# A change to a kernel

A Trainium2 kernel in Tile. Each change is traced through the code before it is run; then its result is given, and at the end why.

## The inputs

From the reference program:

~~~python
D_MODEL = 1024
BATCH = 1
SEQ = 256
DEPTH = 1
M_HEADS = 4
M_HEAD_DIM = 128
M_WIDTH = M_HEADS * M_HEAD_DIM
M_CONV = 4
M_CHUNK = 64
A_HEADS = 8
A_HEAD_DIM = 64
A_WIDTH = A_HEADS * A_HEAD_DIM
MOBA_BLOCK = 256
MOBA_TOPK = 3
Q_BLOCK = 64
ROPE_THETA = 10000.0
D_FF = ((8 * D_MODEL + 3 * 256 - 1) // (3 * 256)) * 256
N_MOD = 6
IN_SPLITS = (M_WIDTH, M_WIDTH, M_WIDTH, M_WIDTH, M_HEADS, M_HEADS, A_WIDTH, A_WIDTH, A_WIDTH, D_MODEL, D_MODEL)
D_IN = 4 * M_WIDTH + 2 * M_HEADS + 3 * A_WIDTH + 2 * D_MODEL
F_GATE_OFFSET = 4 * M_WIDTH + M_HEADS
RMS_EPS = 1e-6
POOL_WINDOWS = (2, 4, 8, 16)
N_POOL_GROUPS = len(POOL_WINDOWS)
POOL_GROUP_DIM = D_MODEL // 8
POOL_WIDTH = N_POOL_GROUPS * POOL_GROUP_DIM
SSD_WIDTH = D_MODEL
SSD_HEAD_DIM = 64
SSD_HEADS = SSD_WIDTH // SSD_HEAD_DIM
SSD_GROUPS = 2
HEADS_PER_GROUP = SSD_HEADS // SSD_GROUPS
SSD_STATE = 128
SSD_CONV = 4
SSD_CHUNK = 128
CONV_DIM = SSD_WIDTH + 2 * SSD_GROUPS * SSD_STATE
PEER_HEADS = 8
D_KEY = 256
def setup_inputs(seed=0):
    out = dict(first_inputs(seed))
    for name, value in second_inputs(seed + 1).items():
        if name != "x":
            out[name + "_2"] = value
    return out
def setup_inputs(seed=0):
    import zlib
    import numpy as np
    out = dict(_drawn_inputs(seed))
    spreads = {}
    factors = {'ada_b': 2.704,
     'norm1_g': 8.0,
     'norm2_g': 7.099,
     'conv_b': 64.0,
     'm_norm_g': 8.0,
     'norm_mix_2': 6.003,
     'norm_ffn_2': 22.064,
     'pool_b_2': 8.0,
     'pool_scale_2': 3.61,
     'conv_b_2': 21.836,
     'd_skip_2': 200.0,
     'ssd_norm_2': 36.118,
     'norm_final_2': 25.711}
    for name, (base, spread) in spreads.items():
        noise = np.random.default_rng([zlib.crc32(name.encode()), seed]).standard_normal(out[name].shape)
        drawn = base * np.exp(spread * noise) if base else spread * noise
        out[name] = jnp.asarray(drawn.astype(out[name].dtype))
    for name, factor in factors.items():
        out[name] = (out[name] * factor).astype(out[name].dtype)
    return out
~~~

## The kernel

This version passes the check below. Parts that the changes do not touch are left out, as marked.

~~~python
from contextlib import ExitStack
import numpy as np
import concourse.bass as bass
import concourse.tile as tile
from concourse import mybir
from concourse._compat import with_exitstack
F32 = mybir.dt.float32
F32R = mybir.dt.float32r
BF = mybir.dt.bfloat16
F16 = mybir.dt.float16
I32 = mybir.dt.int32
U32 = mybir.dt.uint32
AF = mybir.ActivationFunctionType
OP = mybir.AluOpType
AX = mybir.AxisListType
P = 128
T = 256
TE = T + 2
D = 1024
KD = 8
NF = 22
BIG = 1.0e30
TWO_PI = 6.283185307179586
MAGIC = 12582912.0
PI_F = 3.1415925
GSC = 32768.0
PRM = [
    ("ab1", 48), ("ab2", 48), ("n1", 8), ("n2", 8), ("nf", 8), ("nmix", 8), ("nffn", 8), ("nfin", 8),
    ("ssdn", 8), ("bmq", 4), ("bmk", 4), ("bmo", 4), ("baq", 4), ("bak", 4), ("bga", 8), ("bgb", 8),
    ("cw1", 32), ("cb1", 8), ("mng", 4), ("cw2", 48), ("cb2", 12), ("poolb", 4), ("pools", 4), ("dsk", 8),
    ("bif", 1), ("dtb", 1), ("alog", 1),
]
PO = {}
# ... lines 34 to 37 left out
NPRM = _o
CST = [("ident", 128), ("iota", 128), ("invf", 1), ("half_pi", 1)]
CS1 = [("mA", 256), ("tri", 128), ("selr", 512), ("sel4", 512), ("selt", 128), ("rotT", 128)]
CS3 = [("mB", 128), ("invc", 64)]
CO = {}
NCST = []
for _t, _l in enumerate((CST, CS1, CS3)):
    _o = 0
    for _n, _w in _l:
        CO[_n] = (_t, _o, _w)
        _o += _w
    NCST.append(_o)
MIX = [0, 1, 2, 3, 4, 5, 6, 8, 9, 10, 11, 7]
WO2 = [(a, f) for f in MIX for a in range(3)] + [(a, f) for a in range(3, 8) for f in MIX]
@with_exitstack
def two_block_kernel(ctx, tc, I, out, dbg=None):
    nc = tc.nc
    V, S, G, PE = nc.vector, nc.scalar, nc.gpsimd, nc.tensor
    const = ctx.enter_context(tc.tile_pool(name="const", bufs=1))
    ppool = ctx.enter_context(tc.tile_pool(name="pp", bufs=3, space=bass.MemoryType.PSUM))
    spool = ctx.enter_context(tc.tile_pool(name="sp", bufs=5, space=bass.MemoryType.PSUM))
    rawp = ctx.enter_context(tc.tile_pool(name="raw", bufs=4))
    hip = ctx.enter_context(tc.tile_pool(name="hi", bufs=3))
    lop = ctx.enter_context(tc.tile_pool(name="lo", bufs=3))
    hpool = ctx.enter_context(tc.tile_pool(name="hp", bufs=1))
    front = ctx.enter_context(ExitStack())
    smallp = front.enter_context(tc.tile_pool(name="small", bufs=2))
    adap = front.enter_context(tc.tile_pool(name="ada", bufs=2))
    ring = [0]
    def rawt():
        ring[0] += 1
        if ring[0] % 3 == 0 and "back" not in cur:
            return adap.tile([P, 1024], F32, name="ada")
        return rawp.tile([P, 1024], F32, name="raw")
    cur = {}
    tab = {"pre": None, "ops": []}
    def after(ins, prev):
        tc.add_manual_dep(ins.ins, prev.ins.name, mybir.DependencyInfo(
            mybir.DependencyClass.NoSync, mybir.DependencyReason.DATA), reason="issue order")
    def table(name):
        p = S.preload_act_table_set(name)
        for o in tab["ops"] or [tab["pre"]]:
            if o is not None:
                after(p, o)
        tab["pre"], tab["ops"] = p, []
    def lnexp():
        table("natural_log_exp_and_others")
    def silu_set():
        table("silu_and_others")
    def act(*a, **k):
        i = S.activation(*a, **k)
        after(i, tab["pre"])
        tab["ops"].append(i)
        return i
    def pp():
        return ppool.tile([P, 512], F32, name="pp")
    def sp():
        return spool.tile([P, 512], F32, name="sp")
    prm = const.tile([P, NPRM], F32, name="prm")
    cst = [const.tile([P, NCST[0]], F32, name="cst"), None, None]
    xT = const.tile([P, KD, T], F32, name="xT")
    hH = hpool.tile([P, KD, TE], F32R, name="hH")
    hL = hpool.tile([P, KD, TE], F32R, name="hL")
    cur["crow1"] = crow = smallp.tile([P, D], F32, name="crow", bufs=1)
    mod = const.tile([P, 96], F32, name="mod")
    gs = const.tile([P, 4, KD], F32, name="gs")
    ones = const.tile([P, P], F32, name="ones")
    def dma(dst, src):
        tc.keep_in_program_order(nc.sync.dma_start(dst, src))
    p1 = ExitStack()
    q1 = p1.enter_context(tc.tile_pool(name="q1", bufs=1))
    smo = q1.tile([P, 4, T], F32, name="smo")
    vm = q1.tile([P, 2, 512], F32, name="vm")
# ... lines 111 to 115 left out
    eps = const.tile([P, 1], F32, name="eps")
    V.memset(eps, 1e-6)
    eps2 = const.tile([P, 1], F32, name="eps2")
    V.memset(eps2, 1e-12)
    def pc(n, i=0, w=1):
        o, _ = PO[n]
        return prm[:, o + i:o + i + w]
    def cs_(n):
        t, o, w = CO[n]
        return cst[t][:, o:o + w]
# ... lines 126 to 128 left out
    def ada_list(w, ms, kind="g"):
        return [(kind[(i * KD + k) % len(kind)], I["ada%d" % w][m, k], (w, m, k)) for i, m in enumerate(ms) for k in range(KD)]
    def w_items(name, n, mix=(), lo=0, at=None):
        at = at or {}
        for j, a in enumerate(mix):
            at.setdefault(lo + (j * (n - lo)) // len(mix), []).append(a)
        for i in range(n):
            items.append(("w", I[name][i], None))
            items.extend(at.get(i, []))
    late = []
    def front_ada(k):
        if k < KD:
            items.append(("d", I["ada1"][1, k], (1, 1, k)))
            items.append(("d", I["ada1"][0, k], (1, 0, k)))
    for k in range(KD):
        front_ada(k)
        items.append(("w", I["wst"][k], None))
        items.append(("w", I["wst"][8 + k], None))
    items.append(("c", None, None))
    attn = ada_list(1, [2, 3, 4], "d")
    w_items("win", 28, attn[:22], 11)
    w_items("pmo", 8, attn[22:])
    w_items("wout", 8)
    ffn = ada_list(1, [5], "d") + [("c", None, None)] + ada_list(2, [0, 1, 2, 3, 4], "d")
    w_items("wgu", 44, ffn[3:30], 12, {6: ffn[:1], 8: ffn[1:2], 10: ffn[2:3]})
    w_items("wdn", 22, ffn[30:])
    w_items("win2", 24)
    w_items("wout2", 12)
    w_items("wq", 16)
    w_items("edn", 128)
    w_items("eup", 128, [("c", None, None)] + ada_list(2, [5], "d"), 68)
    LA = 2 if 1 else 3
    st = {"pos": 0, "prep": 0}
    held = {}
    def prep(pos):
# ... lines 164 to 167 left out
        while st["prep"] < min(upto, len(items)):
# ... lines 169 to 172 left out
            elif kind == "w":
                raw = rawt()
                dma(raw, ap)
                hi = hip.tile([P, 1024], F32R, name="hi")
                lo = lop.tile([P, 1024], F32R, name="lo")
                cur["hi"] = S.activation(hi, raw, AF.Copy)
                cur["n"] = cur.get("n", 0) + 1
                if cur.get("gp") and cur["n"] % cur["gp"] == 0:
                    G.tensor_tensor(lo, raw, hi.bitcast(F32), OP.subtract)
                else:
                    cur["lo"] = V.tensor_tensor(lo, raw, hi.bitcast(F32), OP.subtract)
                    if cur["n"] < 3:
                        paced(cur["lo"], "mt0")
                held[i] = (hi, lo)
            else:
                raw = rawt()
# ... lines 189 to 191 left out
    def do_ada(kind, raw, info):
# ... lines 193 to 198 left out
        def rest():
            if kind == "g":
                S.activation(raw, raw, AF.Copy, accum_out=mod[:, o:o + 1])
            if k == KD - 1 and (w, m) not in ((1, 0), (1, 1)):
                V.tensor_tensor(mod[:, o - 7:o + 1], mod[:, o - 7:o + 1], pc("ab%d" % w, m * 8, 8), OP.add)
        if kind == "d" or (w, m) == (1, 0):
            flush()
            rest()
        else:
            pending.append(rest)
    pending = []
    def flush():
        while pending:
            pending.pop(0)()
    def ada_run():
        while st["pos"] < len(items) and items[st["pos"]][0] != "w":
            i = st["pos"]
            prep(i)
            flush()
            if items[i][0] != "c":
                do_ada(items[i][0], held.pop(i), items[i][2])
            st["pos"] += 1
    def nxt():
        flush()
        ada_run()
        i = st["pos"]
        prep(i)
        st["pos"] += 1
        return held.pop(i)
    def mcol(w, m, k):
        o = (w - 1) * 48 + m * 8 + k
        return mod[:, o:o + 1]
    def mm3(ps, lh, ll, rh, rl, start, stop):
        m = PE.matmul(ps, lh, rh, start=start, stop=False)
        PE.matmul(ps, lh, rl, start=False, stop=False)
        PE.matmul(ps, ll, rh, start=False, stop=stop)
        return m
    cur["h"] = (hH, hL, T)
    def proj(ps):
        hi, lo = nxt()
        mH, mL, n = cur["h"]
        for k in range(KD):
            b = slice(k * P, (k + 1) * P)
            m = mm3(ps[:, :n], hi[:, b], lo[:, b], mH[:, k, :n], mL[:, k, :n], k == 0, k == KD - 1)
            if k == 0 and lag["wait"]:
                lag["wait"] -= 1
                if lag["wait"] == 0:
                    after(m, lag["mm"])
    lag = {"wait": 0}
    gens = []
    def paced(ins, to="lo"):
        after(ins, cur[to])
        return ins
    def tick():
        if gens:
            try:
                next(gens[0])
            except StopIteration:
                gens.pop(0)
    def drain_gens():
        while gens:
            tick()
    def rstd_of(ps, n, name, bias=None, pool=None):
        pool = pool or smallp
        l = pool.tile([P, T], F32, name="lnt", bufs=1)
        act(l, ps, AF.Ln, bias=eps if bias is None else bias, scale=1.0 / n)
        r = pool.tile([P, T], F32, name=name, bufs=1)
        act(r, l, AF.Exp, scale=-0.5)
        cur["lnt"] = l
        return r
    def sumsq_mm(ps, sq, k, n):
        PE.matmul(ps, ones, sq, start=(k == 0), stop=(k == n - 1))
    def square(src, scale=None):
        sq = smallp.tile([P, T], F32, name="sq", bufs=3)
        if scale is None:
            S.activation(sq, src, AF.Square)
        else:
            S.activation(sq, src, AF.Square, scale=scale)
        return sq
    def make_gs(i, w, msc, gname):
        V.scalar_tensor_tensor(gs[:, i], mod[:, (w - 1) * 48 + msc * 8:][:, :8], 1.0, pc(gname, 0, 8), OP.add, OP.mult)
    def mod_tile(dH, dL, rstd, i, w, msh, k, pool=None, dve=False):
        t = (pool or smallp).tile([P, T], F32, name="mt", bufs=3)
        g, b = gs[:, i, k:k + 1], mcol(w, msh, k)
        cur.setdefault("mt0", V.scalar_tensor_tensor(t, xT[:, k], g, rstd, OP.mult, OP.mult))
        if dve:
            V.tensor_scalar(dH[:, k, :T], t, b, None, op0=OP.add)
        else:
            S.activation(dH[:, k, :T], t, AF.Identity, bias=b)
        V.scalar_tensor_tensor(dL[:, k, :T], t, b, dH[:, k, :T].bitcast(F32), OP.add, OP.subtract)
    def modulate(dH, dL, rstd, i, w, msh, pool=None, dve=False):
        for k in range(KD):
            mod_tile(dH, dL, rstd, i, w, msh, k, pool, dve)
        cur["h"] = (dH, dL, T)
    def residual(emit, w, m, gi, wsh, msh, dH, dL, scale=None, plain=False, post=None, wait=2):
        acc = smallp.tile([P, T], F32, name="acc", bufs=1)
        accp = smallp.tile([P, T], F32, name="accp", bufs=1) if plain else None
# ... lines 296 to 299 left out
        for e in range(8):
# ... lines 301 to 304 left out
            if post is not None:
                src = smallp.tile([P, T], F32, name="mt", bufs=3)
# ... lines 307 to 333 left out
    def load_bias_row(dst, ap):
        dma(dst, bass.AP(tensor=ap.tensor, offset=ap.offset, ap=[[0, P], [1, D]]))
    with p1:
        w1 = p1.enter_context(tc.tile_pool(name="w1", bufs=2))
        cst[1] = q1.tile([P, NCST[1]], F32, name="cst1")
        posr = q1.tile([P, T], I32, name="posr")
        bv = q1.tile([P, D], F32, name="bv")
        wif = q1.tile([P, KD, 64], F32, name="wif")
        def late1():
            load_bias_row(bv, I["bv"])
            dma(cst[0], I["cst0"])
            pa = I["pos"]
            dma(posr, bass.AP(tensor=pa.tensor, offset=pa.offset, ap=[[0, P], [1, T]]))
            dma(wif, I["wif"])
            dma(cst[1], I["cst1"])
        late.insert(0, late1)
        sin_t = q1.tile([P, T], F32, name="sin_t")
        cos_t = q1.tile([P, T], F32, name="cos_t")
        nps = sp()
        sqs = [q1.tile([P, 512], F32, name="sx%d" % k, tag=("rt", "ro", "rin", "E")[k]) for k in range(4)]
# ... lines 354 to 364 left out
        nA = const.tile([16, 1], F32, name="nA")
        act(nA, pc("alog")[0:16], AF.Exp)
        accs = [sp() for _ in range(5)] + [pp()]
        mvs = [pp(), pp()]
        for k in range(KD):
            ada_run()
            mk = mod[:, :16].rearrange("p (m k) -> p m k", k=8)[:, :, k]
            V.tensor_tensor(mk, mk, prm[:, PO["ab1"][0]:][:, :16].rearrange("p (m k) -> p m k", k=8)[:, :, k], OP.add)
            V.scalar_tensor_tensor(gs[:, 0, k:k + 1], mod[:, 8 + k:9 + k], 1.0, pc("n1", k), OP.add, OP.mult)
            mod_tile(hH, hL, r1, 0, 1, 0, k)
            qh, ql = nxt()
            oh, ol = nxt()
            def mv():
                for th in range(2):
                    tb = slice(th * P, th * P + P)
                    mm3(mvs[th], hH[:, k, tb], hL[:, k, tb], oh[:, 512:], ol[:, 512:], k == 0, k == KD - 1)
# ... lines 381 to 384 left out
            for e in range(12):
                hi, lo = (qh, ql) if e < 8 else (oh, ol)
                b = slice((e % 8) * P, (e % 8 + 1) * P)
                o = accs[e // 2][:, (e % 2) * T:(e % 2 + 1) * T]
                PE.matmul(o, hi[:, b], hH[:, k, :T], start=(k == 0 and e % 2 == 0), stop=False, skip_group_check=True)
                PE.matmul(o, hi[:, b], hL[:, k, :T], start=False, stop=False, skip_group_check=True)
                PE.matmul(o, lo[:, b], hH[:, k, :T], start=False, stop=(k == KD - 1 and e % 2 == 1), skip_group_check=True)
            if k < KD - 1:
                mv()
        ada_run()
        wifH = q1.tile([P, KD, 64], F32R, name="wifH")
        wifL = q1.tile([P, KD, 64], F32R, name="wifL")
# ... lines 397 to 401 left out
        li = q1.tile([4, T], F32, name="li")
        fp = q1.tile([4, T], F32, name="fp")
        S.activation(li, gp[0:4, :T], AF.Identity, bias=pc("bif")[0:4])
        S.activation(fp, gp[32:36, :T], AF.Identity, bias=pc("bif")[32:36])
        grow = q1.tile([4, T], F32, name="grow")
        Mrow = q1.tile([4, T], F32, name="Mrow")
        thr = q1.tile([4, T], F32, name="thr")
        Frow = q1.tile([4, T], F32, name="Frow")
        t4 = q1.tile([4, T], F32, name="t4")
        l4 = q1.tile([4, T], F32, name="l4")
        S.activation(t4, fp, AF.Abs)
        act(t4, t4, AF.Exp, scale=-1.0)
        act(l4, t4, AF.Ln, bias=1.0)
        V.scalar_tensor_tensor(l4, fp, 0.0, l4, OP.min, OP.subtract)
        o4 = q1.tile([4, T], F32, name="o4")
# ... lines 417 to 422 left out
        trig = q1.tile([P, 4, T], F32, name="trig", tag="ro")
# ... lines 424 to 432 left out
        for bits in (5, 13, 21):
            c = np.floor(rest * 2.0 ** bits) / 2.0 ** bits
            parts.append(float(c))
            rest -= c
        parts.append(float(rest))
        for c in parts:
            V.scalar_tensor_tensor(ang, k2, -c, ang, OP.mult, OP.add)
# ... lines 440 to 442 left out
        S.activation(aab, ang, AF.Abs)
        act(cos_t, aab, AF.Sin, scale=-1.0, bias=cs_("half_pi"))
        zp = [q1.tile([P, 3 + T], F32, name="zp%d" % i) for i in range(4)]
        for z in zp:
            G.memset(z[:, 0:3], 0.0)
        qk = q1.tile([P, 8, T], F32, name="qk")
        def conv(z, wn, wi, acc):
            S.activation(acc, z[:, 0:T], AF.Copy, scale=pc(wn, wi * 4))
            for j in range(1, 4):
                V.scalar_tensor_tensor(acc, z[:, j:j + T], pc(wn, wi * 4 + j), acc, OP.mult, OP.add)
        for i in range(8):
            z = zp[i % 4]
            S.activation(z[:, 3:], accs[i // 2][:, (i % 2) * T:(i % 2 + 1) * T], AF.Identity,
                         bias=pc("bmq" if i < 4 else "bmk", i % 4))
            acc = w1.tile([P, T], F32, name="acc")
            conv(z, "cw1", i, acc)
            act(qk[:, i], acc, AF.Silu, bias=pc("cb1", i))
        for i in range(4):
            S.activation(smo[:, i], accs[4 + i // 2][:, (i % 2) * T:(i % 2 + 1) * T], AF.Identity, bias=pc("bmo", i))
        def vproj(dst, bo):
            pss = [pp(), pp()]
            for s in range(4):
                hi, lo = nxt()
                for kq in range(2):
                    k = 2 * s + kq
                    b = slice(kq * 512, kq * 512 + 512)
                    for th in range(2):
                        tb = slice(th * P, th * P + P)
                        mm3(pss[th], hH[:, k, tb], hL[:, k, tb], hi[:, b], lo[:, b], k == 0, k == KD - 1)
                tick()
            for th in range(2):
                V.tensor_tensor(dst[:, th], pss[th], bv[:, bo:bo + 512], OP.add)
        hm = q1.tile([P, 4, T], F32, name="hm")
        lnexp()
        def mlstm():
            gcp = sp()
            for sb in range(2):
                PE.matmul(gcp[:, sb * 4:sb * 4 + 4], grow[:, sb * P:(sb + 1) * P], ident[0:4, 0:4], start=True, stop=True)
            gcol = q1.tile([P, 2, 4], F32, name="gcol")
            V.tensor_copy(gcol, gcp[:, :8].rearrange("p (s h) -> p s h", s=2))
            E = q1.tile([P, 4, 384], F32, name="E")
            sel4 = cs_("sel4")
            for hp in range(2):
                mb = sp()
                for j in range(2):
                    h = 2 * hp + j
                    PE.matmul(mb[:, j * T:(j + 1) * T], sel4[0:4, h * P:(h + 1) * P], Mrow, start=True, stop=True)
                for j in range(2):
                    h = 2 * hp + j
                    V.scalar_tensor_tensor(E[:, h, 0:T], mb[:, j * T:(j + 1) * T], gcol[:, 0, h:h + 1], cs_("mA"),
                                           OP.subtract, OP.max)
                    V.scalar_tensor_tensor(E[:, h, T:384], mb[:, j * T + P:(j + 1) * T], gcol[:, 1, h:h + 1],
                                           cs_("mA")[:, :P], OP.subtract, OP.max)
                act(E[:, 2 * hp:2 * hp + 2], E[:, 2 * hp:2 * hp + 2], AF.Exp, scale=-1.0)
                yield
            for h in range(4):
                ss = sp()
# ... lines 500 to 502 left out
                if h % 2:
                    yield
            yield
            act(thr, t4, AF.Exp, scale=-1.0)
            dn = sp()
# ... lines 508 to 511 left out
            da = w1.tile([P, T], F32, name="da", bufs=1)
            S.activation(da, dn[:, :T], AF.Abs)
            V.tensor_tensor(da, da, dn[:, T:], OP.max)
            rd = w1.tile([P, T], F32, name="rd", bufs=1)
            V.reciprocal(rd, da)
            nps = []
            for hp in range(2):
                nm = sp()
                for j in range(2):
                    h = 2 * hp + j
                    PE.matmul(nm[:, j * T:(j + 1) * T], vm[:, 0, h * P:(h + 1) * P], E[:, h, 0:T], start=True, stop=False)
                    PE.matmul(nm[:, j * T + P:(j + 1) * T], vm[:, 1, h * P:(h + 1) * P], E[:, h, T:], start=False, stop=True)
                nps.append(nm)
            yield
            yield
            selr = cs_("selr")
            for hp in range(2):
                rb = sp()
                for j in range(2):
                    h = 2 * hp + j
                    PE.matmul(rb[:, j * T:(j + 1) * T], selr[:, h * P:(h + 1) * P], rd, start=True, stop=True)
                rs = w1.tile([P, 512], F32, name="rs", bufs=3)
                S.activation(rs, rb, AF.Copy)
                V.tensor_tensor(hm[:, 2 * hp:2 * hp + 2].rearrange("p a b -> p (a b)"), nps[hp], rs, OP.mult)
                yield
            for hp in range(2):
                hv = hm[:, 2 * hp:2 * hp + 2].rearrange("p a b -> p (a b)")
                sq = w1.tile([P, 512], F32, name="sq5", tag="rs", bufs=3)
                S.activation(sq, hv, AF.Square)
                ms = sp()
                PE.matmul(ms, ones, sq, start=True, stop=True)
                ln = w1.tile([P, 512], F32, name="ln5", tag="rs", bufs=3)
                act(ln, ms, AF.Ln, scale=1.0 / P, bias=eps)
                act(ln, ln, AF.Exp, scale=-0.5)
                V.tensor_tensor(hv, hv, ln, OP.mult)
                yield
        gens.append(mlstm())
        rin = q1.tile([P, 8, T], F32, name="rin")
        ro = q1.tile([P, 8, T], F32, name="ro")
        cb = cos_t[:, None, :].to_broadcast([P, 2, T])
        sb_ = sin_t[:, None, :].to_broadcast([P, 2, T])
        def rope(i):
            ps = sp()
            PE.matmul(ps, cs_("rotT"), rin[:, i:i + 2].rearrange("p a t -> p (a t)"), start=True, stop=True)
            rt = w1.tile([P, 2, T], F32, name="rot", tag="rs", bufs=3)
            V.tensor_tensor(ro[:, i:i + 2], rin[:, i:i + 2], cb, OP.mult)
            V.tensor_tensor(rt, ps.rearrange("p (a t) -> p a t", a=2), sb_, OP.mult)
            V.tensor_tensor(ro[:, i:i + 2], ro[:, i:i + 2], rt, OP.add)
        for i in range(8):
            ps = pp()
            proj(ps)
            S.activation(rin[:, i], ps[:, :T], AF.Identity, bias=pc("baq" if i < 4 else "bak", i % 4))
            tick()
            if i % 2 == 0 and i:
                rope(i - 2)
        rope(6)
        va = q1.tile([P, 2, 512], F32, name="va")
        vproj(va, 512)
        drain_gens()
        ya = q1.tile([P, 2, 4, T], F32R, name="ya", tag="qk")
        yaH, yaL = ya[:, 0], ya[:, 1]
        identr = q1.tile([P, P], F32R, name="identr")
        S.activation(identr, ident, AF.Copy)
        trir = q1.tile([P, P], F32R, name="trir")
        S.activation(trir, cs_("tri"), AF.Copy)
        def moba():
            P1 = q1.tile([P, 8, T], F32, name="P1", tag="rin")
            P0 = q1.tile([P, 8, P], F32, name="P0", tag="rt")
            nm = q1.tile([P, 16], F32, name="nm")
            sm = q1.tile([P, 16], F32, name="sm")
            for tt in (1, 0):
                ns = (tt + 1) * P
                for c in range(4):
                    if c % 2 == 0:
                        pair = [sp(), sp()]
                        for j in range(2):
                            r = 2 * (c // 2) + j
                            for i, ps in enumerate(pair):
                                rows = slice(64 * i, 64 * i + 64)
                                PE.matmul(ps[:, j * T:j * T + ns], ro[rows, r, tt * P:(tt + 1) * P], ro[rows, 4 + r, :ns],
                                          start=j == 0, stop=False, skip_group_check=True)
                        for ps in pair:
                            PE.matmul(ps.rearrange("p (g s) -> p g s", g=2)[:, :, tt * P:ns], identr,
                                      trir[:, None, :].to_broadcast([P, 2, P]), start=False, stop=True, skip_group_check=True)
                    ps = pair[c % 2]
                    c0 = tt * 8 + c * 2
                    V.tensor_reduce(nm[:, c0:c0 + 2], ps.rearrange("p (g s) -> p g s", g=2)[:, :, :ns], AX.X, OP.max)
                    V.tensor_scalar(nm[:, c0:c0 + 2], nm[:, c0:c0 + 2], -0.125, None, op0=OP.mult)
                    for j in range(2):
                        h = 4 * (c // 2) + 2 * j + c % 2
                        dst = P1[:, h] if tt else P0[:, h]
                        act(dst, ps[:, j * T:j * T + ns], AF.Exp, scale=0.125, bias=nm[:, c0 + j:c0 + j + 1],
                            accum_out=sm[:, c0 + j:c0 + j + 1])
                    if c % 2:
                        yield
            rc = q1.tile([P, 16], F32, name="rc")
            V.reciprocal(rc, sm)
            def norm(hp):
                for h in (2 * hp, 2 * hp + 1):
                    for tt, Pt in enumerate((P0, P1)):
                        c = tt * 8 + 4 * (h // 4) + 2 * (h % 2) + h // 2 % 2
                        V.tensor_scalar(Pt[:, h], Pt[:, h], rc[:, c:c + 1], None, op0=OP.mult)
            norm(0)
            yield
            for hp in range(4):
                ptile = w1.tile([P, 2, 384], F32, name="PT")
                for j in range(2):
                    h = 2 * hp + j
                    tp = sp()
                    PE.transpose(tp[:, 0:P], P0[:, h], ident)
                    PE.transpose(tp[:, P:T], P1[:, h, 0:P], ident)
                    PE.transpose(tp[:, T:384], P1[:, h, P:T], ident)
                    S.activation(ptile[:, j], tp[:, :384], AF.Copy)
                if hp < 3:
                    norm(hp + 1)
                yield
                yp = sp()
                for j in range(2):
                    h = 2 * hp + j
                    PE.matmul(yp[64 * j:64 * j + 64, 0:T], va[:, 0, h * 64:h * 64 + 64], ptile[:, j, 0:T], start=True, stop=False)
                    PE.matmul(yp[64 * j:64 * j + 64, P:T], va[:, 1, h * 64:h * 64 + 64], ptile[:, j, T:], start=False, stop=True)
                S.activation(yaH[:, hp], yp[:, :T], AF.Copy)
                V.tensor_tensor(yaL[:, hp], yp[:, :T], yaH[:, hp].bitcast(F32), OP.subtract)
        gens.append(moba())
        sg = q1.tile([P, 8, 2, T], F32, name="sg")
        ymH = q1.tile([P, 4, T], F32R, name="ymH", tag="vm")
        ymL = q1.tile([P, 4, T], F32R, name="ymL", tag="E")
        def gates(n):
            for h in range(4):
                paced(act(smo[:, h], smo[:, h], AF.Sigmoid), "hi")
                V.scalar_tensor_tensor(hm[:, h], hm[:, h], pc("mng", h), smo[:, h], OP.mult, OP.mult)
                S.activation(ymH[:, h], hm[:, h], AF.Copy)
                V.tensor_tensor(ymL[:, h], hm[:, h], ymH[:, h].bitcast(F32), OP.subtract)
                if h % 2:
                    yield
            for i in range(0, n, 2):
                v = sg[:, i:i + 2, 0]
                paced(act(v, v, AF.Sigmoid), "hi")
                yield
        direct = False
        for n in range(16):
            ab, i = n // 8, n % 8
            if n == 9:
                table("sigmoid_and_others")
                direct = True
                gens.append(gates(8))
            ps = pp()
            proj(ps)
            if direct:
                act(sg[:, i, ab], ps[:, :T], AF.Sigmoid, bias=pc("bgb", i))
            else:
                S.activation(sg[:, i, ab], ps[:, :T], AF.Identity, bias=pc("bga" if ab == 0 else "bgb", i))
            tick()
        drain_gens()
        act(sg[:, 0, 1], sg[:, 0, 1], AF.Sigmoid)
        ada_run()
        mgH = q1.tile([P, 8, T], F32R, name="mgH", tag="rin")
        mgL = q1.tile([P, 8, T], F32R, name="mgL", tag="ro")
        nfe = const.tile([P, KD], F32, name="nfe")
        V.tensor_tensor(nfe, pc("nf", 0, 8), pc("nf", 0, 8), OP.mult)
        V.tensor_scalar(nfe, nfe, 1e-6, None, op0=OP.add)
        for e in range(8):
            ps = pp()
            hi, lo = nxt()
            for j, (yH, yL) in enumerate(((ymH, ymL), (yaH, yaL))):
                for k in range(4):
                    b = slice((j * 4 + k) * P, (j * 4 + k + 1) * P)
                    mm3(ps[:, j * T:(j + 1) * T], hi[:, b], lo[:, b], yH[:, k], yL[:, k], k == 0, k == 3)
            V.tensor_tensor(sg[:, e].rearrange("p a b -> p (a b)"), sg[:, e].rearrange("p a b -> p (a b)"), ps, OP.mult)
            V.tensor_tensor(sg[:, e, 0], sg[:, e, 0], sg[:, e, 1], OP.add)
            S.activation(mgH[:, e], sg[:, e, 0], AF.Copy)
            V.tensor_tensor(mgL[:, e], sg[:, e, 0], mgH[:, e].bitcast(F32), OP.subtract)
        lnexp()
        act(nfe, nfe, AF.Ln)
# ... lines 686 to 690 left out
        o2, _ = residual(lambda ps, e: proj(ps), 1, 2, 1, 1, 3, hH, hL)
        r2 = rstd_of(o2[:, :T], D, "rstd")
    silu_set()
    with ExitStack() as p2:
        fpool = p2.enter_context(tc.tile_pool(name="ff", bufs=1))
        w2 = p2.enter_context(tc.tile_pool(name="w2", bufs=2))
        crow2 = fpool.tile([P, D], F32, name="crow2")
        def late2():
            load_bias_row(crow2, I["cr"][1:2])
            act(crow2, crow2, AF.Silu)
            cur["crow2"] = crow2
        late.append(late2)
        fH = fpool.tile([P, NF, T], F32R, name="fH")
        fL = fpool.tile([P, NF, T], F32R, name="fL")
        nH = fpool.tile([P, KD, T], F32R, name="nH")
        nL = fpool.tile([P, KD, T], F32R, name="nL")
        def prescaled(ps, rstd, name, pool):
            t = pool.tile([P, T], F32, name=name)
            c = pool.tile([P, 1], F32, name=name + "c")
            V.tensor_copy(c, ps[:, T:T + 1])
            V.tensor_tensor(t, ps[:, :T], rstd, OP.mult)
            return t, c
        for f in range(NF):
# ... lines 714 to 717 left out
            s_ = w2.tile([P, T], F32, name="fs")
            fv = w2.tile([P, T], F32, name="fv")
            if f < 4:
                t, c = prescaled(pg, r2, "tg", w2)
                act(s_, t, AF.Silu, bias=c)
                t, c = prescaled(pu, r2, "tu", w2)
                V.scalar_tensor_tensor(fv, t, c, s_, OP.add, OP.mult)
# ... lines 725 to 735 left out
        def down(ps, e):
            for f in range(NF):
                b = e * NF + f
                if b % 8 == 0:
                    cur["s"] = nxt()
                hi, lo = cur["s"]
                c = slice((b % 8) * P, (b % 8 + 1) * P)
                mm3(ps[:, :T], hi[:, c], lo[:, c], fH[:, f], fL[:, f], f == 0, f == NF - 1)
        ada_run()
        flush()
        make_gs(2, 2, 1, "nmix")
        V.tensor_tensor(gs[:, 2], gs[:, 2], pc("nf", 0, 8), OP.mult)
        o2, accp = residual(down, 1, 5, 2, 2, 0, hH, hL, scale=nfe, plain=True, wait=2)
        rb = rstd_of(o2[:, :T], D, "rstd", eps2)
# ... lines 750 to 754 left out
    with ExitStack() as p3:
        q3 = p3.enter_context(tc.tile_pool(name="q3", bufs=1))
        w3 = p3.enter_context(tc.tile_pool(name="w3", bufs=2))
        cst[2] = q3.tile([P, NCST[2]], F32, name="cst2")
        G.dma_start(cst[2], I["cst2"])
        wdt = q3.tile([P, KD, 16], F32, name="wdt")
        G.dma_start(wdt, I["wdt"])
        plw = q3.tile([P, 4, P], F32, name="plw")
        G.dma_start(plw, I["plw"])
        wdtH = q3.tile([P, KD, 16], F32R, name="wdtH")
        wdtL = q3.tile([P, KD, 16], F32R, name="wdtL")
        S.activation(wdtH, wdt, AF.Copy)
        V.tensor_tensor(wdtL, wdt, wdtH.bitcast(F32), OP.subtract)
        nH = q3.tile([P, KD, T], F32R, name="nH")
        nL = q3.tile([P, KD, T], F32R, name="nL")
        mixP = q3.tile([P, 4, 2, T], F32R, name="mixP")
        zp = [q3.tile([P, 3 + T], F32, name="yp%d" % i) for i in range(3)]
        for z in zp:
            G.memset(z[:, 0:3], 0.0)
        up = [q3.tile([P, 16 + T], F32, name="up%d" % i) for i in range(4)]
# ... lines 775 to 779 left out
        dt = q3.tile([16, T], F32, name="dt")
        da_ = q3.tile([16, T], F32, name="da_")
        ea = q3.tile([16, T], F32, name="ea")
        Arow32 = q3.tile([32, T], F32, name="Arow")
        V.memset(Arow32, 0.0)
        Arow = Arow32[0:16]
        dc = q3.tile([16, 1], F32, name="dc")
        V.tensor_tensor(dc, dp[0:16, T:T + 1], pc("dtb")[0:16], OP.add)
        V.tensor_tensor(dt, dp[0:16, :T], rb[0:16], OP.mult)
        S.activation(dt, dt, AF.Identity, bias=dc)
        S.activation(ea, dt, AF.Abs)
        act(ea, ea, AF.Exp, scale=-1.0)
        act(ea, ea, AF.Ln, bias=1.0)
        V.scalar_tensor_tensor(dt, dt, 0.0, ea, OP.max, OP.add)
        V.tensor_scalar(da_, dt, nA, -1.0, op0=OP.mult, op1=OP.mult)
        o16 = q3.tile([16, T], F32, name="o16", tag="ea")
        V.memset(o16, 1.0)
        V.tensor_tensor_scan(Arow, o16, da_, 0.0, OP.mult, OP.add)
        xc = q3.tile([P, 12, T], F32, name="xc")
        cols = q3.tile([P, 2, 2, 16], F32, name="cols")
        xtok = q3.tile([P, 2, D], F32, name="xtok")
        cbT = q3.tile([P, 2, 384], F32, name="cbT")
        ArS = q3.tile([P, 384], F32R, name="ArS")
        id16 = q3.tile([P, 16], F32R, name="id16")
# ... lines 804 to 807 left out
        identr = q3.tile([P, P], F32R, name="identr")
        S.activation(identr, ident, AF.Copy)
        trir = q3.tile([P, P], F32R, name="trir")
        S.activation(trir, cs_("mB"), AF.Copy)
        yv = q3.tile([P, 8, T], F32, name="yv")
        M = q3.tile([P, 16, 384], F32, name="M")
        zc = [0]
        def xtile(i):
# ... lines 816 to 819 left out
            if cur["h"][2] == TE:
                c = w3.tile([P, 1], F32, name="zc")
                V.tensor_copy(c, ps[:, T:T + 1])
                V.tensor_tensor(z[:, 3:], ps[:, :T], rb, OP.mult)
                S.activation(z[:, 3:], z[:, 3:], AF.Identity, bias=c)
            else:
                S.activation(z[:, 3:], ps[:, :T], AF.Copy)
            conv(z, "cw2", i, xc[:, i])
        def xsilu(i):
            return act(xc[:, i], xc[:, i], AF.Silu, bias=pc("cb2", i))
        cp = sp()
        for a, src in enumerate((dt, Arow)):
# ... lines 832 to 840 left out
        for i in (8, 9, 10, 11):
# ... lines 842 to 846 left out
            for h in range(4 * i - 32, 4 * i - 28):
                ab = sp()
                se = id16[:, h:h + 1].to_broadcast([P, P])
                PE.matmul(ab[:, :384], se, ArS, start=True, stop=False, skip_group_check=True)
                PE.matmul(ab.rearrange("p (g s) -> p g s", g=2)[:, :, :P], identr, trir[:, None, :].to_broadcast([P, 2, P]),
                          start=False, stop=True, skip_group_check=True)
                paced(act(M[:, h, :T], ab[:, :T], AF.Exp, bias=cols[:, 1, 0, h:h + 1]), "hi")
                act(M[:, h, T:], ab[:, T:384], AF.Exp, bias=cols[:, 1, 1, h:h + 1])
        def ytr(hp):
            ps = sp()
            for sb in range(2):
                PE.transpose(ps[:, sb * P:(sb + 1) * P], xc[:, hp, sb * P:(sb + 1) * P], ident)
            paced(V.tensor_tensor(xtok[:, :, hp * P:(hp + 1) * P].rearrange("p s (h c) -> p s h c", h=2),
                                  ps[:, :T].rearrange("p (s h c) -> p s h c", s=2, h=2),
                                  cols[:, 0, :, 2 * hp:2 * hp + 2].unsqueeze(3).to_broadcast([P, 2, 2, 64]), OP.mult))
        def ymix(hp):
            yp = sp()
            for j in range(2):
                h = 2 * hp + j
                PE.matmul(yp[64 * j:64 * j + 64, :T], xtok[:, 0, h * 64:h * 64 + 64], M[:, h, 0:T], start=True, stop=False)
            for j in range(2):
                h = 2 * hp + j
                PE.matmul(yp[64 * j:64 * j + 64, P:T], xtok[:, 1, h * 64:h * 64 + 64], M[:, h, T:], start=False, stop=True)
            paced(V.scalar_tensor_tensor(yv[:, hp], xc[:, hp], pc("dsk", hp), yp[:, :T], OP.mult, OP.add))
        def poolg(i):
            u = up[i]
            w = 2 << i
            prev = u
            for lv in range(i + 1):
                s_ = w3.tile([P, 16 + T], F32, name="win%d" % lv)
                lo_ = (2 << lv) - 1
                sh = 1 << lv
                paced(V.tensor_tensor(s_[:, lo_:], prev[:, lo_:], prev[:, lo_ - sh:16 + T - sh], OP.add))
                prev = s_
            mx = w3.tile([P, T], F32, name="mx")
# ... lines 882 to 885 left out
        def pool_out(i, mx):
            pl = sp()
            PE.matmul(pl[:, :T], plw[:, i], mx, start=True, stop=True)
            V.tensor_scalar(pv[:, i], pl[:, :T], pc("poolb", i), pc("pools", i), op0=OP.add, op1=OP.mult)
            S.activation(mixP[:, i, 0], pv[:, i], AF.Copy)
            V.tensor_tensor(mixP[:, i, 1], pv[:, i], mixP[:, i, 0].bitcast(F32), OP.subtract)
        pv = q3.tile([P, 4, T], F32, name="pv")
        def rescale(k, prev):
            after(V.scalar_tensor_tensor(xT[:, k], xT[:, k], pc("nf", k), rstdf, OP.mult, OP.mult), prev)
        def ptile(i):
            ps = pp()
            proj(ps)
            S.activation(up[i][:, 16:], ps[:, :T], AF.Copy)
        ptile(0)
        silu_set()
        for i in (8, 9, 10, 11):
            paced(xsilu(i), "hi")
        pool_out(0, poolg(0))
        ptile(1)
# ... lines 905 to 910 left out
        for i in range(8):
            xtile(i)
            xsilu(i)
            m = M[:, 2 * i:2 * i + 2]
            paced(V.tensor_tensor(m, m, cbT[:, i // 4:i // 4 + 1].to_broadcast([P, 2, 384]), OP.mult))
            if i > 0:
                ytr(i - 1)
            if i > 1:
                ymix(i - 2)
        for i in (2, 3):
# ... lines 921 to 924 left out
            else:
                ymix(7)
                mixS = q3.tile([P, 8, 2, T], F32R, name="mixS", tag="M")
            pool_out(i, poolg(i))
        nps = sp()
        ya_ = smallp.tile([P, T], F32, name="accp", bufs=1)
        for i in range(8):
            ps = pp()
            proj(ps)
            sz = w3.tile([P, T], F32, name="sz")
            act(sz, ps[:, :T], AF.Silu)
            rescale(i, V.tensor_tensor(yv[:, i], yv[:, i], sz, OP.mult))
            sq = square(yv[:, i])
            S.activation(mixS[:, i, 0], yv[:, i], AF.Copy, scale=pc("ssdn", i))
            V.scalar_tensor_tensor(mixS[:, i, 1], yv[:, i], pc("ssdn", i), mixS[:, i, 0].bitcast(F32), OP.mult, OP.subtract)
            if i == 0:
                V.tensor_copy(ya_, sq)
# ... lines 942 to 949 left out
        def out2(ps, e):
# ... lines 951 to 959 left out
            for a, f in run:
                b = WO2.index((a, f))
                if b % 8 == 0:
                    cur["s"] = nxt()
                hi, lo = cur["s"]
                c = slice((b % 8) * P, (b % 8 + 1) * P)
                m_ = mixS[:, f] if f < 8 else mixP[:, f - 8]
                o = ob["ps"][a][:, :T] if f < 8 else ob["ps"][a][:, T:]
                PE.matmul(o, hi[:, c], m_[:, 0], start=f == 0, stop=False, skip_group_check=True)
                PE.matmul(o, hi[:, c], m_[:, 1], start=False, stop=False, skip_group_check=True)
                PE.matmul(o, lo[:, c], m_[:, 0], start=False, stop=f in (7, 11), skip_group_check=True)
        ada_run()
        flush()
        make_gs(3, 2, 4, "nffn")
        o2, _ = residual(out2, 2, 2, 3, 2, 3, hH, hL, post=rs3)
    front.close()
    cur["back"] = True
    wp = ctx.enter_context(tc.tile_pool(name="wp", bufs=1))
    W = [wp.tile([P, 64, T], F32, name="W0"), None]
    i1d = wp.tile([P, T, 2], F16, name="i1d")
    i2d = wp.tile([P, T, 2], F16, name="i2d")
    gd = [wp.tile([P, T, 2], F16, name="gd%d" % j) for j in range(2)]
    iob = wp.tile([P, P], F16, name="iob")
    V.tensor_copy(iob, cs_("iota"))
    def dblock(n2):
        ps = pp()
        proj(ps)
        act(W[n2 // 64][:, n2 % 64], ps[:, :T], AF.Gelu)
    with ExitStack() as p4:
        q4 = p4.enter_context(tc.tile_pool(name="q4", bufs=1))
        w4 = p4.enter_context(tc.tile_pool(name="w4", bufs=1))
        keys = q4.tile([P, 2, 8, P], F32, name="keys")
        G.dma_start(keys, I["keys"])
        qT = q4.tile([P, 16, T], F32, name="qT")
        se = [[q4.tile([P, P], F32, name="se%d%d" % (tt, hf)) for hf in range(2)] for tt in range(2)]
        gat = [q4.tile([P, 8, 16], F32, name="gat%d" % tt) for tt in range(2)]
        def topk(hq, tt):
# ... lines 997 to 999 left out
            for hf in range(2):
                s_ = w4.tile([P, 4, P], F32, name="s%d" % hf)
# ... lines 1002 to 1006 left out
                v = w4.tile([P, 4, 16], F32, name="v%d" % hf)
                x = w4.tile([P, 4, 16], U32, name="x%d" % hf)
                for h in range(4):
                    paced(V.max(v[:, h, 0:8], s_[:, h]))
                    paced(V.max_index(x[:, h, 0:8], v[:, h, 0:8], s_[:, h]))
                    paced(V.match_replace(s_[:, h], v[:, h, 0:8], s_[:, h], -3.0e38))
# ... lines 1013 to 1015 left out
                xf = w4.tile([P, 4, 16], F16, name="xf%d" % hf)
# ... lines 1017 to 1019 left out
            cand = w4.tile([P, 4, 16, 16], F32, name="cand")
# ... lines 1021 to 1023 left out
            ts_ = w4.tile([P, 4, 16], F32, name="ts_")
            po = w4.tile([P, 4, 16], U32, name="po")
# ... lines 1026 to 1033 left out
            for hf in range(2):
                ju = w4.tile([P, 64], U32, name="ju")
# ... lines 1036 to 1040 left out
                jf = w4.tile([P, 64, 2], F16, name="jf")
                V.tensor_copy(jf, ju.unsqueeze(2).to_broadcast([P, 64, 2]))
                eq = w4.tile([P, 64, 8, 2], F16, name="eq")
# ... lines 1044 to 1052 left out
            su = w4.tile([P, 4], F32, name="su")
# ... lines 1054 to 1057 left out
            if hq == 1:
# ... lines 1059 to 1063 left out
                gr = w4.tile([P, P], F32, name="gr")
# ... lines 1065 to 1070 left out
        nH = q4.tile([P, KD, T], F32R, name="nH")
        nL = q4.tile([P, KD, T], F32R, name="nL")
        for i in range(16):
            ps = pp()
            proj(ps)
            if i < 4:
                c = w4.tile([P, 1], F32, name="qc", bufs=2)
# ... lines 1078 to 1099 left out
    wp1 = ctx.enter_context(tc.tile_pool(name="wp1", bufs=1))
    W[1] = wp1.tile([P, 64, T], F32, name="W1")
    q5 = ctx.enter_context(tc.tile_pool(name="q5", bufs=2))
    GT = 8
    def gstage(hf):
        for g0 in range(0, T, GT):
            tsl = slice(g0, g0 + GT)
            A = q5.tile([P, GT, 64, 2], F16, name="A")
# ... lines 1108 to 1110 left out
            B = q5.tile([P, 2, GT, 32, 2], F16, name="B")
# ... lines 1112 to 1125 left out
    def wsplit(n2):
        src = W[n2 // 64][:, n2 % 64:n2 % 64 + 4]
        out = []
        for j in range(2):
            if n2 == 0:
                wH, wL = (q5.tile([P, 2, T], F32R, name="w" + t, tag=t) for t in "AB")
            elif j == 0:
                wHL = hpool.tile([P, 2, 4, T], F32R, name="wHL", tag="hH" if n2 % 8 == 0 else "hL")
# ... lines 1134 to 1148 left out
        for _ in range(3 if n2 % 4 == 0 else 2):
# ... lines 1150 to 1158 left out
        def sigmoid():
            for j in range(8):
                b = slice(j * P, (j + 1) * P)
                after(V.reciprocal(e[:, b], e[:, b]), cur["lo"])
                yield
            V.tensor_tensor(c, c, e, OP.mult)
# ... lines 1165 to 1173 left out
    def half(tag):
        return q5.tile([P, 512], F32R, name="xr", tag=tag)
# ... lines 1176 to 1202 left out
    def grow():
        g = mod[:, 48 + 40:48 + 48]
        g2 = q5.tile([P, 16], F32R, name="g2", tag="A")
# ... lines 1206 to 1218 left out
    def umm(qs, hl, w, n2, prev=None):
        (hi, lo), (wH, wL) = hl, w[n2 % 4]
        m = None
        for i, (l, u) in enumerate(((wH, hi), (wL, hi), (wH, lo))):
            for q in qs:
                a, b = q // 2, slice((q % 2) * 512, (q % 2) * 512 + 512)
                m = PE.matmul(oacc[q], l[:, a * P:(a + 1) * P], u[:, b], start=n2 == 0 and i == 0,
                              stop=n2 == 127 and i == 2, skip_group_check=True)
                if prev is not None:
                    after(m, prev)
                    prev = None
        return m
    NLAST = 3
# ... lines 1232 to 1240 left out
        for _ in range(3 - n2 % 2):
# ... lines 1242 to 1254 left out
    ss = q5.tile([P, 8], F32, name="ss", tag="B")
# ... lines 1256 to 1276 left out
def _layout(inputs):
    f = np.float32
    a = {k: np.asarray(v) for k, v in inputs.items()}
    def cols(v):
        return np.asarray(v).reshape(-1, P).T
    def slabs(w):
        k, n = w.shape
        return np.ascontiguousarray(w.reshape(k // P, P, n // P, P).transpose(2, 1, 0, 3))
    prm = np.zeros((P, NPRM), f)
    def put(n, v):
        o, w = PO[n]
        prm[:v.shape[0], o:o + w] = v
    win = a["w_in"][0]
    b_in = a["b_in"][0]
    M = 512
# ... lines 1292 to 1318 left out
    def cput(n, v):
        t, o, w = CO[n]
        cst[t][:v.shape[0], o:o + w] = v
# ... lines 1322 to 1329 left out
    cput("invf", np.tile(f(10000.0) ** (-half), 4)[:, None].astype(f))
# ... lines 1331 to 1347 left out
    def ada(w):
        return np.ascontiguousarray(w.reshape(D, 6, KD, P).transpose(1, 2, 3, 0))
    def vslab(w):
        return w.reshape(4, 2, P, 512).transpose(0, 2, 1, 3)
    def full(w):
        return slabs(w).reshape(-1, P, 1024)
    def flat(w, order=None):
        b = slabs(w).transpose(0, 2, 1, 3)
        b = b.reshape(-1, P, P) if order is None else np.stack([b[e, f] for e, f in order])
        return np.ascontiguousarray(b.reshape(-1, 8, P, P).transpose(0, 2, 1, 3)).reshape(-1, P, 1024)
# ... lines 1358 to 1374 left out
    C = np.ascontiguousarray
# ... lines 1376 to 1390 left out
def _trace(nc, arrays, debug=False):
    I = {}
    for name, v in arrays.items():
        I[name] = nc.dram_tensor("in_" + name, v.shape, mybir.dt.from_np(v.dtype), kind="ExternalInput").ap()
    out = nc.dram_tensor("out_0", (T, D), F32, kind="ExternalOutput").ap()
    dbg = nc.dram_tensor("dbg_0", (P, KD, T), F32, kind="ExternalOutput").ap() if debug else None
    with tile.TileContext(nc, schedule_with_timeline_sim=True) as tc:
        two_block_kernel(tc, I, out, dbg)
def kernel(**inputs):
    import concourse.bacc as _bacc
    from concourse.bass_utils import run_bass_kernel_spmd as _run
    arrays = _layout(inputs)
    nc = _bacc.Bacc("TRN2", target_bir_lowering=False, num_devices=1)
    _trace(nc, arrays)
    r = _run(nc, [{"in_" + k: v for k, v in arrays.items()}], core_ids=[0])
    got = r.results[0]["out_0"]
    return np.ascontiguousarray(got).reshape(1, T, D)
~~~

## The check

Each version is built for the chip and then run in the instruction-level simulator with its race detector on. The run must end, and the outputs must be finite and agree with the reference within bounds. A version can fail by a data race, a semaphore race, a deadlock, NaN or inf, wrong values, a read of memory that it has not written, or a refusal by the build. The simulator fills memory that was never written with NaN and refuses most reads of bytes that still belong to an earlier tile. Tile gives a tile its slot at its first write; tiles of one tag take their slots in the order in which the code first writes them, while other ready work may be reordered; a deadlock over slots is found when the kernel is built. The race detector takes semaphore waits and drains, with what follows from them, as order. Queue order serves between TensorE's matmuls and transposes, except in the row-tile case below; on another engine it does not order a compute instruction's write after an earlier compute instruction's read, whatever the distance. It also counts as data races, when nothing orders them, two engines on one PSUM bank and 32-partition quadrant, reads included; two matmuls from different row tiles of one tiling mode into one bank and quadrant; and two Pool instructions in which different Q7 cores both read or both write the same 16 partitions, the cores being counted from each operand's start partition. A wait on an engine's compute instruction covers its earlier compute instructions. Most reads of SBUF or PSUM bytes last written under another tensor's name are refused, padding included.

## Change 1, to the kernel above

~~~diff
--- before.py
+++ after.py
@@ -146,7 +146,7 @@
         items.append(("w", I["wst"][8 + k], None))
     items.append(("c", None, None))
     attn = ada_list(1, [2, 3, 4], "d")
-    w_items("win", 28, attn[:22], 11)
+    w_items("win", 28, attn[:22], 13)
     w_items("pmo", 8, attn[22:])
     w_items("wout", 8)
     ffn = ada_list(1, [5], "d") + [("c", None, None)] + ada_list(2, [0, 1, 2, 3, 4], "d")
@@ -469,7 +469,8 @@
                     for th in range(2):
                         tb = slice(th * P, th * P + P)
                         mm3(pss[th], hH[:, k, tb], hL[:, k, tb], hi[:, b], lo[:, b], k == 0, k == KD - 1)
-                tick()
+                for _ in range(2):
+                    tick()
             for th in range(2):
                 V.tensor_tensor(dst[:, th], pss[th], bv[:, bo:bo + 512], OP.add)
         hm = q1.tile([P, 4, T], F32, name="hm")
@@ -561,13 +562,13 @@
             ps = pp()
             proj(ps)
             S.activation(rin[:, i], ps[:, :T], AF.Identity, bias=pc("baq" if i < 4 else "bak", i % 4))
-            tick()
+            for _ in range(1 + (i > 3)):
+                tick()
             if i % 2 == 0 and i:
                 rope(i - 2)
         rope(6)
+        drain_gens()
         va = q1.tile([P, 2, 512], F32, name="va")
-        vproj(va, 512)
-        drain_gens()
         ya = q1.tile([P, 2, 4, T], F32R, name="ya", tag="qk")
         yaH, yaL = ya[:, 0], ya[:, 1]
         identr = q1.tile([P, P], F32R, name="identr")
@@ -611,8 +612,10 @@
                     for tt, Pt in enumerate((P0, P1)):
                         c = tt * 8 + 4 * (h // 4) + 2 * (h % 2) + h // 2 % 2
                         V.tensor_scalar(Pt[:, h], Pt[:, h], rc[:, c:c + 1], None, op0=OP.mult)
-            norm(0)
-            yield
+            for hp in range(4):
+                norm(hp)
+                if hp % 2:
+                    yield
             for hp in range(4):
                 ptile = w1.tile([P, 2, 384], F32, name="PT")
                 for j in range(2):
@@ -622,8 +625,6 @@
                     PE.transpose(tp[:, P:T], P1[:, h, 0:P], ident)
                     PE.transpose(tp[:, T:384], P1[:, h, P:T], ident)
                     S.activation(ptile[:, j], tp[:, :384], AF.Copy)
-                if hp < 3:
-                    norm(hp + 1)
                 yield
                 yp = sp()
                 for j in range(2):
@@ -633,10 +634,11 @@
                 S.activation(yaH[:, hp], yp[:, :T], AF.Copy)
                 V.tensor_tensor(yaL[:, hp], yp[:, :T], yaH[:, hp].bitcast(F32), OP.subtract)
         gens.append(moba())
+        vproj(va, 512)
         sg = q1.tile([P, 8, 2, T], F32, name="sg")
         ymH = q1.tile([P, 4, T], F32R, name="ymH", tag="vm")
         ymL = q1.tile([P, 4, T], F32R, name="ymL", tag="E")
-        def gates(n):
+        def gates():
             for h in range(4):
                 paced(act(smo[:, h], smo[:, h], AF.Sigmoid), "hi")
                 V.scalar_tensor_tensor(hm[:, h], hm[:, h], pc("mng", h), smo[:, h], OP.mult, OP.mult)
@@ -644,26 +646,15 @@
                 V.tensor_tensor(ymL[:, h], hm[:, h], ymH[:, h].bitcast(F32), OP.subtract)
                 if h % 2:
                     yield
-            for i in range(0, n, 2):
-                v = sg[:, i:i + 2, 0]
-                paced(act(v, v, AF.Sigmoid), "hi")
-                yield
-        direct = False
+        table("sigmoid_and_others")
+        gens.append(gates())
         for n in range(16):
             ab, i = n // 8, n % 8
-            if n == 9:
-                table("sigmoid_and_others")
-                direct = True
-                gens.append(gates(8))
             ps = pp()
             proj(ps)
-            if direct:
-                act(sg[:, i, ab], ps[:, :T], AF.Sigmoid, bias=pc("bgb", i))
-            else:
-                S.activation(sg[:, i, ab], ps[:, :T], AF.Identity, bias=pc("bga" if ab == 0 else "bgb", i))
+            act(sg[:, i, ab], ps[:, :T], AF.Sigmoid, bias=pc("bga" if ab == 0 else "bgb", i))
             tick()
         drain_gens()
-        act(sg[:, 0, 1], sg[:, 0, 1], AF.Sigmoid)
         ada_run()
         mgH = q1.tile([P, 8, T], F32R, name="mgH", tag="rin")
         mgL = q1.tile([P, 8, T], F32R, name="mgL", tag="ro")
~~~

### Trace

1. The diff in order:
   - `w_items("win", 28, attn[:22], 13)`: the 22 ada items now start at slab 13 instead of 11 (tags raw, ada).
   - `vproj`: two `tick()` per slab step instead of one.
   - q/k loop: a second `tick()` for i > 3.
   - `drain_gens()` moves ahead of `va`. `vproj(va, 512)` moves from before moba's definition to after `gens.append(moba())`.
   - moba: norms regrouped as `for hp in range(4): norm(hp)` with a yield after each odd hp. The per-head-pair `norm(hp + 1)` is gone.
   - `gates()` loses its sg part. `table("sigmoid_and_others")` runs before the 16-slab loop, which now always applies Sigmoid into `sg`. The trailing sigmoid of `sg[:, 0, 1]` goes.

2. The win list. Insert positions are `13 + (j * 15) // 22` for j = 0..21: j = 0 gives 13, j = 11 gives 13 + 165 // 22 = 20, and j = 21 gives 13 + 315 // 22 = 27. All are below 28, so `items.extend(at.get(i, []))` emits every one. Slabs consumed: 8 in the q/k loop, 4 in `vproj`, 16 in the gate loop, total 28. The order of raw and ada tiles follows the list through `rawt()`. The body of `prep` is partly left out. What is printed shows no lost item.

3. The q/k loop now ticks mlstm 4 + 4 × 2 = 12 times. mlstm's printed yields are: 2 in the E loop, 2 after odd heads, 1, 2 (the double yield), 2 in the rb loop, 2 in the last loop, total 11. That is with part of the ss loop left out. The twelfth tick ends it. Either way `drain_gens()` follows `rope(6)`, so mlstm is fully emitted before `ya` (tag qk) and before moba. Its readers of `qk`, `vm` and `E` come earlier in the code, and Tile tracks their release for the later tiles of those tags. This closes without harm.

4. Does moving `vproj` after `gens.append(moba())` let moba read `va` too early? `gens` is empty after `drain_gens()`, so `gens[0]` is moba. In `vproj`, steps s = 0..3 each run `for _ in range(2): tick()`, eight ticks. Only after the s loop comes `V.tensor_tensor(dst[:, th], pss[th], bv[:, bo:bo + 512], OP.add)`, the printed write of `va`.

   Running moba by hand:
   - Tick 1 (s = 0): tt = 1, c = 0 and 1, stops at `if c % 2: yield`.
   - Tick 2 (s = 0): tt = 1, c = 2 and 3, yield.
   - Tick 3 (s = 1): tt = 0, c = 0 and 1, yield.
   - Tick 4 (s = 1): tt = 0, c = 2 and 3, yield.
   - Tick 5 (s = 2): `rc`, `norm(0)`, `norm(1)`, yield.
   - Tick 6 (s = 2): `norm(2)`, `norm(3)`, yield.
   - Tick 7 (s = 3): hp = 0, `ptile`, six transposes, two copies, yield.
   - Tick 8 (s = 3): resumes at `yp = sp()` and emits `PE.matmul(yp[64 * j:64 * j + 64, 0:T], va[:, 0, h * 64:h * 64 + 64], ptile[:, j, 0:T], start=True, stop=False)` for h = 0 and 1, then those with `va[:, 1, ...]`. It then copies `yaH[:, 0]` and `yaL[:, 0]`, does the hp = 1 transposes and yields.

   So tick 8 emits four matmuls that read `va` before the two lines that write it. Had there been seven ticks, the write would have come first; it is short by one tick.

5. Does some other line write `va` first, or delay moba by a tick? `va = q1.tile([P, 2, 512], F32, name="va")` only names the tile, and its default tag is its own, so no sibling tile's data stands in. The printed code has no other write of `va`. The generator runs Python in trace order, so the dependency tracker sees the reads first: there is no earlier write to order them after, and the later V adds become writes after reads. A slot is given at the first write, so at these reads the tile has none. Another generator at the head of `gens` would delay moba, but `drain_gens()` has emptied the list, and the calls inside `vproj` are `nxt()` and `mm3`, whose printed lines append nothing to `gens`. `prep` is partly left out, but `late` callbacks concern DMAs in their printed forms. The finding stands: a read of never-written bytes, on columns 0–127 of both halves of `va`.

6. Norm regrouping. `rc` is written by `V.reciprocal(rc, sm)` after all sixteen `sm` columns (c0 = 8, 10, 12, 14, then 0, 2, 4, 6, two each). All eight heads are scaled before the first transpose, over P0 and P1. Each `norm(hp)` covers heads 2hp and 2hp + 1 once, so no head is scaled twice. Nothing wrong here.

7. Activation sets. moba's Exp calls lie in ticks 1 to 4, all emitted inside `vproj` and so before `table("sigmoid_and_others")`, whose `after(p, o)` puts the load behind every recorded op. Later moba work uses `AF.Copy`, and the Trainium skill's ScalarE page says such cheap functions are in every set. `gates()` then uses Sigmoid only. The set stays right.

8. Gate values. Every `sg[:, i, ab]` gets one Sigmoid with bias `bga` for ab = 0 and `bgb` for ab = 1. Formerly ab = 0 and n = 8 were Identity first and Sigmoid later; both later calls are gone, so no double Sigmoid remains. With 16 ticks, moba takes ticks 9 to 11 in its own count (yp1 with hp 2, yp2 with hp 3, yp3 and end), then gates its three calls. `drain_gens()` closes the remainder before `ymH` and `yaH` are read by the pmo loop.

9. PSUM slots in the interleaving. `vproj` holds two of three pp banks while moba uses sp only: a pair, or `tp`, or `yp`, each consumed before the next code needs more than five. No circular demand appears in the printed lines. Matmuls into `yp` at partitions 64j share the row tile, being column tiles of one bank.

10. Forecast. The only fault found is step 4's, and it is met on every schedule, since the reads precede the writes in the traced program itself. It should show as a read of `va` bytes nothing has written, whether noticed as an unallocated tile or as unwritten memory. A build refusal over the slotless tile is the nearest alternative, then NaN reaching `yaH`. The rest of the change reads as sound.

Verdict before the run: it reads memory that it has not written, or goes out of bounds (chance of passing: 3 in 100).

### Result

The version read memory that it had not written, or went out of bounds.

~~~text
RuntimeError: Attempt to read data for sbuf tensor va_1208 (id: 176) accessed memory that's uninitialized
~~~

## Trying a fix

Step 4 found this fault. The message's `va_1208 (id: 176)` is its `va`, and the "uninitialized" read is the eighth tick's matmul. A repair must keep that tick behind `vproj`'s closing adds; one tick in the last slab step does so.

~~~diff
--- before.py
+++ after.py
@@ -470,5 +470,5 @@
                         tb = slice(th * P, th * P + P)
                         mm3(pss[th], hH[:, k, tb], hL[:, k, tb], hi[:, b], lo[:, b], k == 0, k == KD - 1)
-                for _ in range(2):
+                for _ in range(2 - s // 3):
                     tick()
             for th in range(2):
~~~

Steps 0 to 3 now tick 2, 2, 2 and 1 times, seven in all, so `moba` stops after the hp = 0 transposes and the adds write `va` before any `yp` matmul. The gate loop's 16 ticks still hold four for `moba` and three for `gates`. All Exp calls stay before the sigmoid table. What remains is a slot deadlock or a fault in left-out lines that the early stop hid; neither is apparent. Chance of passing: 88 in 100.

The patched version passed the check.

The pass confirms that seven ticks leave the adds ahead of the first `va` read; it was not run on a chip. The patch cures the fault, and takes one tick out of `vproj`. "must keep that tick behind" is too narrow: a second `yield` before `yp = sp()` would let the eighth tick stay. "All Exp calls" holds for `moba`'s: `rstd_of` emits another later, after `lnexp()`.

## Why change 1 failed

The deciding rule is the order in which the code is traced, with the check's ban on reading memory that nothing has written. A read emitted before its tile's first write has no write to wait for. In the kernel before the change, `vproj(va, 512)` stood ahead of moba's definition, so `va` was written first.

A chip would be harmed too: by the code, the attention output for heads 0 and 1 would be formed from whatever those SBUF bytes hold (not run).

The trace in hindsight. The forecast was right, and step 4's tick count decided it.

False in step 4: "before the two lines that write it". It is one line run twice, for th = 0 and 1. Also its order, "for h = 0 and 1, then those with `va[:, 1, ...]`": the loop emits both halves for each head in turn. Nor is `yaL[:, 0]` copied: it is the result of a subtract. Step 7's "uses Sigmoid only" is false as well: `gates()` also calls `S.activation(ymH[:, h], hm[:, h], AF.Copy)`, and copy is in every set. Step 5's account of the `late` callbacks is too narrow: `late2` also runs `act(crow2, crow2, AF.Silu)`, though it is appended only after this section. Step 5's list of the calls inside `vproj` also leaves out `pp()`, `tick()` and the adds; by the printed lines none of these appends to `gens`. None of these alters the finding.

Three further counts hold for the failing version: 28 slabs, 11 printed mlstm yields, ticks 9 to 11 for the rest of moba. In the patched version moba's rest takes ticks 8 to 11, which leaves the 16 gate ticks enough for `gates()`.

The result settles step 10's doubt: it is an uninitialized read of an SBUF tensor, not a build refusal over a slotless tile. Steps 2, 3 and 5 rested partly on left-out lines.

To carry over. When a generator is advanced inside a function that also writes a tile the generator reads, count the ticks up to that write against the yields ahead of the first read, because the trace order of the two decides which comes first.
